# A change to a kernel

A Trainium2 kernel in Tile. Each change is traced through the code before it is run; then its result is given, and at the end why.

## The inputs

From the reference program:

~~~python
D_MODEL = 2048
BATCH = 1
SEQ = 256
DEPTH = 2
CHUNK = 64
EPS = 1e-6
NEG_INF = -1e30
ROPE_THETA = 500000.0
N_HEADS_A = 8
HEAD_DIM = 128
ROT_DIM = HEAD_DIM // 4
N_IDX_HEADS = 8
IDX_DIM = 64
IDX_ROT_DIM = IDX_DIM // 4
TOPK_MAX = 256
Q_BLOCK = 128
WIDTH_A = N_HEADS_A * HEAD_DIM
WIDTH_B = D_MODEL // 4
SSM_GROUP = 16
N_SSM_GROUPS = WIDTH_B // SSM_GROUP
SSM_STATE = 64
WIDTH_C = D_MODEL // 4
POOL_WINDOWS = (2, 4, 8, 16)
POOL_GROUP = WIDTH_C // 4
N_BRANCH = 3
D_FF = 5504
CONV_WIDTH = 3
Q_W = WIDTH_A
K_W = HEAD_DIM
V_W = HEAD_DIM
QI_W = N_IDX_HEADS * IDX_DIM
KI_W = IDX_DIM
WI_W = N_IDX_HEADS
U_W = WIDTH_B
P_W = WIDTH_C
IN_SPLITS = (Q_W, Q_W + K_W, Q_W + K_W + V_W, Q_W + K_W + V_W + QI_W,
             Q_W + K_W + V_W + QI_W + KI_W, Q_W + K_W + V_W + QI_W + KI_W + WI_W,
             Q_W + K_W + V_W + QI_W + KI_W + WI_W + U_W)
D_IN = Q_W + K_W + V_W + QI_W + KI_W + WI_W + U_W + P_W
kernel_name = "chunk_causal_hybrid_dsa_s5_pool_convffn"
~~~

The reference program's inputs, by name, type and shape:

~~~text
x: float32 [1, 256, 2048]
c: float32 [1, 2048]
positions: int32 [1, 256]
w_ada: float32 [2, 2048, 12288]
b_ada: float32 [2, 12288]
g_norm1: float32 [2, 2048]
g_norm2: float32 [2, 2048]
w_in: float32 [2, 2048, 2888]
g_q: float32 [2, 128]
g_k: float32 [2, 128]
a_re: float32 [2, 32, 64]
a_im: float32 [2, 32, 64]
b_re: float32 [2, 32, 64, 16]
b_im: float32 [2, 32, 64, 16]
c_re: float32 [2, 32, 16, 64]
c_im: float32 [2, 32, 16, 64]
d_skip: float32 [2, 512]
log_dt: float32 [2, 32]
w_glu: float32 [2, 512, 512]
w_pool: float32 [2, 4, 128, 128]
pool_scale: float32 [2, 512]
p_a: float32 [2, 1024, 2048]
p_b: float32 [2, 512, 2048]
p_c: float32 [2, 512, 2048]
w_gate: float32 [2, 3, 2048, 2048]
b_gate: float32 [2, 3, 2048]
w_out: float32 [2, 2048, 2048]
w_up: float32 [2, 2048, 11008]
conv_w: float32 [2, 3, 5504]
conv_b: float32 [2, 5504]
w_down: float32 [2, 5504, 2048]
~~~

## The kernel

This version passes the check below. Parts that the changes do not touch are left out, as marked.

~~~python
import math
from contextlib import ExitStack
from types import SimpleNamespace
import numpy as np
import concourse.bass as bass
import concourse.tile as tile
from concourse import mybir
F32 = mybir.dt.float32
F32R = mybir.dt.float32r
I32 = mybir.dt.int32
AF = mybir.ActivationFunctionType
OP = mybir.AluOpType
AX = mybir.AxisListType
PSUM = bass.MemoryType.PSUM
DEPTH = 2
D = 2048
T = 256
KT = D // 128
H = 8
HI = 8
DI = 64
WB = 512
DFF = 5504
FT = DFF // 128
FA = 22
TOPK = 64
EPS = 1e-6
NEG = -1e30
MARK = -3e38
OFF = -2e38
SCALE = 128 ** -0.5
WINDOWS = (2, 4, 8, 16)
KVW = 64 + 8 + 128 + 128
SLOT = 1024
NRAW, NHI, NLO, NADA, APRE = 4, 4, 3, 4, 4
FREE = "free"
_P, _Q = {}, {}
# ... lines 38 to 44 left out
PW = sum(w for _, w in _P.values())
QW = sum(w for _, w in _Q.values())
C_ID, C_ONE, C_FREQ, C_POOL, C_SEL = 0, 128, 256, 272, 336
CW = 337
def _parts(value, bits, n):
    out, rest = [], value
    for _ in range(n - 1):
        e = math.floor(math.log2(abs(rest)))
        q = 2.0 ** (e - bits + 1)
        p = math.floor(rest / q) * q
        out.append(p)
        rest -= p
    return out + [float(np.float32(rest))]
FREQ = (500000.0 ** (-np.arange(16) * (2.0 / 32))).astype(np.float32)
PIO2 = _parts(math.pi / 2, 12, 4)
LN2 = _parts(math.log(2.0), 14, 2)
MAGIC = 1.5 * 2.0 ** 23
FIRST = 48
ADA_PLAN = ((0, 18), (8, 34), (18, 50), (30, 66), (48, 66), (140, 128), (204, 160), (296, 192), (460, 296), (580, 320), (670, 356), (770, 384))
ADA = [(0, [(1, t), (0, t)], 2 if t < 4 else 4, True) for t in (0, 2, 4, 8, 12)]
# ... lines 65 to 70 left out
EARLY = ("oa", "big8", "qiT", "u", "m2k0", "m2k1", "pt0", "pt1")
class Unit:
    def __init__(self, nk, rhs, evac, after=None, full=False):
        self.nk, self.rhs, self.evac, self.full = nk, rhs, evac, full
        self.cnt, self.ps, self.bank = 0, None, None
        self.after, self.before = after, False
        if after:
            after.before = True
class Pools:
    def __init__(self, early, late):
        self.early, self.late = early, late
    def tile(self, shape, dtype, name, tag, bufs=1):
        pool = self.early if tag in EARLY else self.late
        return pool.tile(shape, dtype, name=name, tag=tag, bufs=bufs)
class Kernel:
    def __init__(self, ctx, tc, a):
        self.tc, self.nc, self.a = tc, tc.nc, a
        nc = self.nc
        self.cpool = ctx.enter_context(tc.tile_pool(name="cpool", bufs=1))
        self.spool = ctx.enter_context(tc.tile_pool(name="spool", bufs=1))
        self.hpool = ctx.enter_context(tc.tile_pool(name="hpool", bufs=1))
        self.epool = ctx.enter_context(tc.tile_pool(name="epool", bufs=1))
        self.psum = ctx.enter_context(tc.tile_pool(name="psum", bufs=1, space=PSUM))
        self.slots = []
# ... lines 95 to 100 left out
        self.raw, self.hi, self.lo = {}, {}, {}
        self.slot_no = 0
        self.ada_tiles, self.ada_next, self.ada_on_pe = {}, 0, True
        dpool = ctx.enter_context(tc.tile_pool(name="dpool", bufs=1, space=bass.MemoryType.DRAM))
        self.x_save = dpool.tile([128, KT, T], F32, name="x_save")
        ctx.enter_context(tc.manual_schedule())
    @staticmethod
    def size(ap):
        n = 1
        for s in ap.shape[1:]:
            n *= s
        return n
    def tt(self, out, a, b, op):
        self.credit -= 0.069 + 1.04e-3 * self.size(out)
        self.nc.vector.tensor_tensor(out, a, b, op=op)
    def stt(self, out, a, s, b, op0, op1):
        self.credit -= (0.069 if isinstance(s, float) else 0.13) + 1.04e-3 * self.size(out)
        self.nc.vector.scalar_tensor_tensor(out, a, s, b, op0=op0, op1=op1)
    def ts(self, out, a, s1, s2, op0, op1=None):
        self.credit -= 0.069 + 0.7e-3 * self.size(out)
        if op1 is None:
            self.nc.vector.tensor_scalar(out, a, s1, None, op0=op0)
        else:
            self.nc.vector.tensor_scalar(out, a, s1, s2, op0=op0, op1=op1)
    def vcopy(self, out, a):
        self.credit -= 0.069 + 0.7e-3 * self.size(out)
        self.nc.vector.tensor_copy(out, a)
    def act(self, out, a, func, bias=0.0, scale=1.0, accum_out=None):
        self.acredit -= 0.2 + 0.833e-3 * self.size(out)
        if accum_out is None:
            self.nc.scalar.activation(out, a, func, bias=bias, scale=scale)
        else:
            self.nc.scalar.activation(out, a, func, bias=bias, scale=scale, accum_out=accum_out)
    def mm(self, out, lhsT, rhs, start=True, stop=True):
        self.nc.tensor.matmul(out, lhsT, rhs, start=start, stop=stop)
    def spawn(self, gen, provides=(), low=False):
        (self.low if low else self.tasks).append((gen, provides))
    def spawn_evac(self, gen):
        self.fresh.append(gen)
    def step_evacs(self):
        for g in list(self.evacs):
            try:
                next(g)
            except StopIteration:
                self.evacs.remove(g)
        self.evacs += self.fresh
        self.fresh = []
    def step_task(self, t, force=False):
        while force or (self.credit > 0 and self.acredit > -1.0):
            try:
                if next(t[0]) is None:
                    return
            except StopIteration:
                (self.tasks if t in self.tasks else self.low).remove(t)
                return
    def step(self):
        self.step_evacs()
        for t in list(self.low):
            self.step_task(t, force=self.ada_on_pe)
        for t in list(self.tasks):
            self.step_task(t)
    def require(self, *keys):
        for key in keys:
            n = 0
            while key not in self.done:
                self.step_evacs()
                for t in self.tasks + self.low:
                    if key[0] in t[1] or n > 20:
                        self.step_task(t, force=True)
                n += 1
                assert n < 1000, key
    def finish(self):
        self.slot_no += 10000
        while self.tasks or self.low or self.evacs or self.fresh:
            self.step_evacs()
            for t in self.tasks + self.low:
                self.step_task(t, force=True)
        self.slot_no -= 10000
    def wait_for(self, *keys):
        for key in keys:
            while key not in self.done:
                yield None
    def bank(self):
        i = self.banks.pop(0)
        return i, self.psum.tile([128, 512], F32, name=f"b{i}", tag=f"b{i}")
    def take_bank(self, left=None):
        while len(self.banks) <= (self.left if left is None else left):
            yield None
        return self.bank()
    def free_bank(self, i):
        if i is not None:
            self.banks.append(i)
    def mm_bank(self):
        n = 0
        while not self.banks:
            self.step_evacs()
            n += 1
            if n > 20:
                for t in self.tasks:
                    self.step_task(t, force=True)
            assert n < 1000
        return self.bank()
    def freeing(self, gen, banks):
        for v in gen:
            if v == FREE:
                self.banks += banks
                banks = []
            else:
                yield v
        self.banks += banks
    def fold(self, ps, tile):
        if ps.shape[1] == T:
            return ps
        x = tile()
        self.act(x, ps[:, T:], AF.Copy)
        yield None
        self.tt(x, x, ps[:, :T], OP.add)
        yield FREE
        yield None
        return x
    def add_scaled(self, x, ps, scale):
        for i in range(ps.shape[1] // T):
            self.stt(x, ps[:, i * T:(i + 1) * T], scale, x, OP.mult, OP.add)
    def fold_tile(self, tag, bufs):
        return lambda: self.epool.tile([128, T], F32, name="fo", tag=tag, bufs=bufs)
    def stream(self, slots, pre=None):
        n = len(self.slots)
        for src, emit in slots:
            self.slots.append(SimpleNamespace(src=src, w=src.shape[1], emit=emit, pre=pre))
            pre = None
        return n
    def block_slots(self, src, blocks):
        assert src.shape[0] == -(-len(blocks) // 8)
        parts = [blocks[i:i + 8] for i in range(0, len(blocks), 8)]
        return [(src[p, :, :len(bl) * 128], self.block_emitter(bl)) for p, bl in enumerate(parts)]
    def stream_blocks(self, src, blocks, pre=None):
        return self.stream(self.block_slots(src, blocks), pre)
    def block_emitter(self, bl):
        def emit(hi, lo):
            for j, (u, k) in enumerate(bl):
                self.block(u, k, hi[:, j * 128:(j + 1) * 128], lo[:, j * 128:(j + 1) * 128])
        return emit
    def block(self, u, k, hi, lo):
        x = u.rhs(k)
        first, last = u.cnt == 0, u.cnt == u.nk - 1
        u.cnt += 1
        if first:
            if u.after:
                ps = u.after.bank[1]
            else:
                u.bank = self.mm_bank()
                ps = u.bank[1]
            u.ps = ps if u.full else ps[:, T:] if u.after else ps[:, :T]
        ps = u.ps
        if u.full:
            self.nc.tensor.matmul(ps, hi, x, start=first, stop=False, skip_group_check=True)
            self.nc.tensor.matmul(ps[:, T:], lo, x[:, :T], start=False, stop=last, skip_group_check=True)
            if last:
                self.spawn_evac(self.freeing(u.evac(ps), [u.bank[0]]))
            return
        ops = [(hi, x[:, :T]), (lo, x[:, :T]), (hi, x[:, T:])]
        if not first:
            ops.reverse()
        shared = bool(u.after or u.before)
        for i, (w, r) in enumerate(ops):
            self.nc.tensor.matmul(ps, w, r, start=first and i == 0 and not u.after,
                                  stop=last and i == 2 and not u.before, skip_group_check=shared)
        if last:
            self.spawn_evac(self.freeing(u.evac(ps), [] if u.before else [(u.after or u).bank[0]]))
    def fetch(self, s):
        if s < len(self.slots):
            o = self.slots[s]
            self.raw[s] = self.spool.tile([128, SLOT], F32, name="raw", tag="raw", bufs=NRAW)
            self.nc.sync.dma_start(self.raw[s][:, :o.w], o.src)
    def make_hi(self, s):
        if s < len(self.slots):
            o = self.slots[s]
            self.hi[s] = self.spool.tile([128, SLOT], F32R, name="whi", tag="whi", bufs=NHI)
            self.act(self.hi[s][:, :o.w], self.raw[s][:, :o.w], AF.Copy)
    def make_lo(self, s):
        if s < len(self.slots):
            o = self.slots[s]
            self.lo[s] = self.spool.tile([128, SLOT], F32R, name="wlo", tag="wlo", bufs=NLO)
            self.tt(self.lo[s][:, :o.w], self.raw.pop(s)[:, :o.w], self.hi[s][:, :o.w].bitcast(F32), OP.subtract)
            self.fetch(s + NRAW)
    def run_stream(self):
        n = len(self.slots)
        for s in range(n):
# ... lines 289 to 291 left out
            self.make_lo(s + NLO - 1)
            if o.pre:
                o.pre()
            o.emit(self.hi.pop(s), self.lo.pop(s))
            self.credit = max(min(self.credit + 2.6 * o.w / SLOT, 2.0), -2.0)
# ... lines 297 to 299 left out
    def start_stream(self):
        for s in range(NHI - 1):
            self.make_hi(s)
        for s in range(NLO - 1):
            self.make_lo(s)
    def exp(self, pool, out, x, w):
        tmp = pool.tile([128, 6, w], F32, name="ftmp", tag="prod")
# ... lines 307 to 335 left out
    def sincos(self, pool, sin, cos, x, w):
        tmp = pool.tile([128, 7, w], F32, name="ftmp", tag="prod")
# ... lines 338 to 386 left out
    def ada_fetch(self, upto):
        while self.ada_next < upto:
            i = self.ada_next
            pool, bufs = self.ada_ring if i < 64 and i % (NADA + APRE) < APRE else (self.cpool, NADA)
            t = pool.tile([128, 1024], F32, name="adaw", tag="adaw", bufs=bufs)
            self.nc.sync.dma_start(t, self.a["w_ada"][i])
            self.ada_tiles[i] = t
            self.ada_next += 1
    def ada_group(self, i0, l, chunks, wt, on_pe, ahead, last):
        def mine(i, n):
            self.ada_fetch(min(i + n, last))
            return [self.ada_tiles.pop(i + j) for j in range(n)]
        m = len(chunks)
# ... lines 400 to 415 left out
        else:
            for g in range(m):
                acc = self.cpool.tile([128, 512], F32, name="acc", tag="acc", bufs=1)
# ... lines 419 to 442 left out
        acc = self.cpool.tile([128, 512], F32, name="acc", tag="acc", bufs=1)
# ... lines 444 to 457 left out
    def ada_columns(self, acc, wt):
        b, ps = yield from self.take_bank()
        for j in range(wt):
            self.nc.tensor.transpose(ps[:, j * 128:(j + 1) * 128], acc[:, j * 128:(j + 1) * 128], self.ident)
        yield None
        return b, ps[:, :128 * wt].rearrange("p (j s) -> p j s", j=wt)
    def ada_done(self, l, part, t, x):
        n = x.shape[1]
        ts = slice(16 * part + t, 16 * part + t + n)
        self.tt(self.mod[l][:, ts], x, self.vec(l, "b_ada")[:, ts], OP.add)
        self.done |= {("mod", l, part, t + j) for j in range(n)}
    def ada_task(self, lo, hi, ahead, last):
        i = sum(2 * wt * len(chunks) for _, chunks, wt, _ in ADA[:lo])
        for l, chunks, wt, on_pe in ADA[lo:hi]:
            yield from self.ada_group(i, l, chunks, wt, on_pe, ahead, last)
            i += 2 * wt * len(chunks)
    def ada_early(self, n):
        return n > np.interp(self.slot_no, *zip(*ADA_PLAN))
    def load_lvecs(self, l):
        self.lvecs = self.cpool.tile([128, QW], F32, name="lvecs", tag="lvecs", bufs=1)
        self.nc.scalar.dma_start(self.lvecs, self.a["lvecs"][l])
    def need_mod(self, l, part):
        self.slot_no += 10000
        self.require(*[("mod", l, part, t) for t in range(KT)])
        self.slot_no -= 10000
    def vec(self, l, name):
        if name in _P:
            o, w = _P[name]
            return self.vecs[:, l, o:o + w]
        o, w = _Q[name]
        return self.lvecs[:, o:o + w]
    def sq_acc(self, x, n):
        sq = self.epool.tile([128, T], F32, name="sq", tag="sq", bufs=3)
        self.act(sq, x, AF.Square)
        yield None
        if n == 0:
            self.sqa = self.cpool.tile([128, T], F32, name="sqa", tag="sqa", bufs=1)
            self.vcopy(self.sqa, sq)
        elif n < KT - 1:
            self.tt(self.sqa, self.sqa, sq, OP.add)
        else:
            self.sql = sq
    def rstd_row(self):
        b, ps = self.mm_bank()
        for i, x in enumerate((self.sqa, self.sql)):
            for j in range(2):
                self.nc.tensor.matmul(ps[:, 256 + j:257 + j], x[:, j * 128:(j + 1) * 128], self.ones[:, :1],
                                      start=i + j == 0, stop=i + j == 2, skip_group_check=True)
        v = self.cpool.tile([128, 2], F32, name="rv", tag="rv", bufs=2)
        self.ts(v, ps[:, 256:258], 1.0 / D, EPS, OP.mult, OP.add)
        self.rsqrt(v, v, 2)
        for j in range(2):
            self.mm(ps[:, j * 128:(j + 1) * 128], v[:, j:j + 1].to_broadcast([128, 128]), self.ident)
        return b, ps
    def rsqrt(self, out, v, w):
        self.nc.gpsimd.tensor_tensor(out, v, self.mhalf.to_broadcast([128, w]), op=OP.pow)
    def norm(self, l, which, x):
        b, ps = self.rstd_row()
        rs = self.epool.tile([128, T], F32, name="rs", tag="rs", bufs=1)
        self.act(rs, ps[:, :T], AF.Copy)
        sh, sc = (0, 1) if which == 1 else (3, 4)
        self.hn = SimpleNamespace(
            l=l, x=x, rs=rs, first=(b, ps[:, :T]), sh=sh, sc=sc, n=0, gain=self.vec(l, "g1" if which == 1 else "g2"),
            g=self.cpool.tile([128, KT], F32, name="gsc", tag="gsc", bufs=2),
            h=self.hpool.tile([128, KT, 2 * T], F32R, name="h", tag="h", bufs=1))
    def hrhs(self, k):
        o = self.hn
        while o.n < min(k + 4, KT):
# ... lines 526 to 534 left out
            ts = [self.epool.tile([128, T], F32, name="nt", tag="nt", bufs=3) for _ in ks]
# ... lines 536 to 546 left out
    def wide_slots(self, src, unit):
        npc, _, per, w = src.shape
        return [(src[p].rearrange("p k w -> p (k w)"), self.wide_emitter(unit, p * per, per, w)) for p in range(npc)]
    def wide_emitter(self, unit, k0, n, w):
        per = 4 if unit.acc else KT
        def emit(hi, lo):
            if k0 % per == 0:
                unit.banks, unit.ps = zip(*[self.mm_bank() for _ in range(2)])
            for i in range(n):
                k = k0 + i
                x = self.hrhs(k)
                wh, wl = hi[:, i * w:(i + 1) * w], lo[:, i * w:(i + 1) * w]
                for t in range(2):
                    ps = unit.ps[t][:, :w]
                    xh = x[:, t * 128:(t + 1) * 128]
                    xl = x[:, T + t * 128:T + (t + 1) * 128]
                    self.mm(ps, xh, wh, start=k % per == 0, stop=False)
                    self.mm(ps, xh, wl, start=False, stop=False)
                    self.mm(ps, xl, wh, start=False, stop=k % per == per - 1)
            if (k0 + n) % per == 0:
                if unit.acc:
                    self.spawn_evac(self.partial(unit, k0 // per, unit.ps, unit.banks, w))
                else:
                    self.spawn_evac(unit.evac(unit.ps, unit.banks))
        return emit
    def partial(self, unit, c, ps, banks, w):
        for t in range(2):
            self.add_up(unit.acc[t][:, :w], ps[t][:, :w], c)
            self.free_bank(banks[t])
        if c == 3:
            yield from unit.evac(unit.acc, (None, None))
    def add_up(self, acc, ps, c):
        if c:
            self.tt(acc, acc, ps, OP.add)
        else:
            self.act(acc, ps, AF.Copy)
    def rope(self, x, nh, half, t):
        c, s = (self.cosq, self.sinq) if half == 16 else (self.cosi, self.sini)
        w = 2 * half
        pa = self.mx.tile([128, nh, w], F32, name="ra", tag="ra", bufs=1)
        pb = self.mx.tile([128, nh, w], F32, name="rb", tag="rb", bufs=1)
        def bc(tab, lo, hi):
            return tab[:, t, lo:hi].unsqueeze(1).to_broadcast([128, nh, hi - lo])
        self.tt(pa, x[:, :, 0:w], bc(c, 0, w), OP.mult)
        self.tt(pb[:, :, 0:half], x[:, :, half:w], bc(s, 0, half), OP.mult)
        self.tt(pb[:, :, half:w], x[:, :, 0:half], bc(s, half, w), OP.mult)
        self.tt(x[:, :, 0:w], pa, pb, OP.add)
    def evac_qi(self, ps, banks):
        st = self.st
        st.qiT = self.mx.tile([128, 4, T], F32, name="qiT", tag="qiT")
        xs = []
        for t in range(2):
            x = self.mx.tile([128, 8, DI], F32, name="qi", tag=f"m2k{t}")
# ... lines 600 to 614 left out
    def evac_kv(self, ps, banks):
        st = self.st
        mx = self.mx
        st.kT = mx.tile([128, T], F32, name="kT", tag="kT")
        st.kiT = mx.tile([128, T], F32, name="kiT", tag="kiT")
        st.v = mx.tile([128, 2, 128], F32, name="v", tag="v")
        st.wi = mx.tile([128, 2, HI], F32, name="wi", tag="wi")
        k = mx.tile([128, 2, 128], F32, name="k", tag="k")
        ki = mx.tile([128, 2, 2, DI], F32, name="ki", tag="ki")
        ss = mx.tile([128, 2], F32, name="ssk", tag="ssk")
# ... lines 625 to 649 left out
    def evac_q(self, c):
        def gen(ps, banks):
            st = self.st
            yield from self.wait_for(("q", st.l, 0) if c else ("qi", st.l))
            if c == 0:
                st.qT = self.mx.tile([128, H, T], F32, name="qT", tag="big8")
            ss = self.mx.tile([128, 2, 4], F32, name="ssq", tag="ssq", bufs=2)
            xs = []
            for t in range(2):
                x = self.mx.tile([128, 4, 128], F32, name="q", tag=f"m2k{t}")
# ... lines 660 to 682 left out
    def index_task(self, t):
        st, mx = self.st, self.mx
        l = st.l
        yield from self.wait_for(("qi", l), ("kv", l))
        nk = 128 * (t + 1)
        per = 512 // nk
        sc = mx.tile([128, nk], F32, name="isc", tag=f"isc{t}")
        order = [h for r in range(2) for h in range(r, HI, 2)]
        for g in range(HI // per):
# ... lines 692 to 699 left out
            rl = mx.tile([128, 512], F32, name="rl", tag=f"pt{t}")
# ... lines 701 to 712 left out
        wk = [mx.tile([128, nk], F32, name="wk", tag=f"wk{i}{t}") for i in range(2)]
        m8 = mx.tile([128, 8], F32, name="m8", tag=f"m8{t}")
# ... lines 715 to 724 left out
        st.bias[t] = sc
        self.done.add(("idx", l, t))
    def attention_task(self, part):
        st, mx, l = self.st, self.mx, self.st.l
# ... lines 729 to 731 left out
        if st.oa is None:
            st.oa = mx.tile([128, H, 2 * T], F32R, name="oa", tag="oa")
        for t in range(2):
# ... lines 735 to 737 left out
            for g in range(part, H // per, 2):
# ... lines 739 to 745 left out
                lg = mx.tile([128, per, nk], F32, name="lg", tag=f"m2k{part}")
                mxv = mx.tile([128, 3, per], F32, name="mxv", tag=f"mxv{part}")
# ... lines 748 to 762 left out
                pt = mx.tile([128, t + 1, per, 128], F32, name="pt", tag=f"pt{part}")
# ... lines 764 to 785 left out
    def evac_copy(self, name, j, dst, tag, c=None):
        def gen(ps):
            if getattr(self.st, dst, None) is None:
                setattr(self.st, dst, self.mx.tile([128, 4, T], F32, name=dst, tag=tag))
            x = getattr(self.st, dst)[:, j]
            if ps.shape[1] == T:
                self.add_up(x, ps, c)
            else:
                yield from self.fold(ps, lambda: x)
            if c in (None, 3):
                self.done.add((name, self.st.l, j))
            return
            yield
        return gen
    def move_p(self):
        st = self.st
        yield from self.wait_for(("qk", st.l, 0), ("qk", st.l, 1), *[("pa", st.l, j) for j in range(4)])
        st.p = self.mx.tile([128, 4, T], F32, name="p", tag="qiT")
        for j in range(4):
            self.act(st.p[:, j], st.pa[:, j], AF.Copy)
            self.done.add(("p", st.l, j))
        yield 1
    def s5_prepare(self, l, mx):
        st = self.p5 = SimpleNamespace()
        def t(name, w=16):
            pool = self.cpool if name in ("r", "sn", "cs", "nsn") else mx
            return pool.tile([128, w], F32, name=name, tag="s_" + name, bufs=1)
        cp = [mx.tile([128, 16, 32], F32, name="cp", tag="cp", bufs=2) for _ in range(2)]
# ... lines 814 to 824 left out
        st.r, st.sn, st.cs = r, sn, cs
        st.nsn = t("nsn", 128)
        self.ts(st.nsn, sn, -1.0, None, OP.mult)
        st.e0 = self.cpool.tile([128, 16, 2, 16], F32, name="e0", tag="e0", bufs=1)
        u1 = mx.tile([128, 16, 8], F32, name="e0a", tag="e0a")
# ... lines 830 to 841 left out
        are, aim = self.vec(l, "a_re"), self.vec(l, "a_im")
# ... lines 843 to 860 left out
        st.cc = self.cpool.tile([128, 2, 16, 32], F32, name="cc", tag="cc", bufs=1)
        tmp = mx.tile([128, 16, 32], F32, name="ctmp", tag="e0t")
# ... lines 863 to 873 left out
    def s5_tables(self, pair):
        p5 = self.p5
        tbs = [self.mx.tile([128, 2, T], F32, name="tb", tag="tb", bufs=2) for _ in pair]
        prs = self.mx.tile([128, 2, 2, 128], F32, name="pr", tag="prod", bufs=2)
# ... lines 878 to 890 left out
    def s5_task(self):
        st, mx, l = self.st, self.mx, self.st.l
        yield from self.wait_for(("p5", l))
        p5 = self.p5
        for j in range(4):
            bp = mx.tile([128, 2, 128], F32, name="bp", tag="bp", bufs=2)
            self.nc.gpsimd.dma_start(bp, self.a["b_ssm"][l, :, j])
            yb, yp = yield from self.take_bank()
            for i0 in (0, 2):
# ... lines 900 to 902 left out
                for i in (i0, i0 + 1):
                    b, ps = yield from self.take_bank()
                    bus.append((b, ps.rearrange("p (c t) -> p c t", c=2)))
                for c in range(2):
                    for i, (b, bu) in zip((i0, i0 + 1), bus):
# ... lines 908 to 910 left out
                for i, tb, (b, bu) in zip((i0, i0 + 1), tbs, bus):
                    p = mx.tile([128, 4, T], F32, name="prod", tag="prod", bufs=2)
                    ps.append(p)
                    self.tt(p[:, 0:2], bu, tb[:, 0:2], OP.mult)
                    self.tt(p[:, 2:4], bu, tb[:, ::-1], OP.mult)
# ... lines 916 to 928 left out
                    yield 1
                for n, (ci, qi) in enumerate(((0, 0), (0, 1), (1, 3), (1, 2))):
                    for i, p in zip((i0, i0 + 1), ps):
                        self.mm(yp[32 * i:32 * i + 32, :T], p5.cc[:, ci, 4 * j + i, :], p[:, qi], start=n == 0,
# ... lines 933 to 935 left out
            g, g2 = (self.epool.tile([128, T], F32, name="yt", tag="sq", bufs=3) for _ in range(2))
# ... lines 937 to 947 left out
        st.yh = mx.tile([128, 4, 2 * T], F32R, name="yh", tag="big8")
        yield from self.split([(st.u[:, j], st.yh[:, j, :T], st.yh[:, j, T:], None) for j in range(4)])
        self.done.add(("y", l))
    def split(self, parts):
        for i in range(len(parts) + 1):
            if i < len(parts):
                x, hi, _, _ = parts[i]
                self.act(hi, x, AF.Copy)
            if i > 0:
                x, hi, lo, key = parts[i - 1]
                self.tt(lo, x, hi.bitcast(F32), OP.subtract)
                if key:
                    self.done.add(key)
                yield 1
    def evac_glu(self, n):
        def gen(ps):
            st = self.st
            if n == 0:
                st.ob = self.mx.tile([128, 4, 2 * T], F32R, name="ob", tag="oa")
            t = self.epool.tile([128, T], F32, name="e1", tag=("sq", "nt")[n % 2], bufs=3)
            self.act(t, ps, AF.Tanh, scale=0.25)
            yield None
            self.stt(st.u[:, n], t, 1.0, st.u[:, n], OP.add, OP.mult)
            self.act(st.ob[:, n, :T], st.u[:, n], AF.Copy, scale=0.25)
            yield None
            self.stt(st.ob[:, n, T:], st.u[:, n], 0.25, st.ob[:, n, :T].bitcast(F32), OP.mult, OP.subtract)
            self.done.add(("ob", st.l, n))
        return gen
    def pool_task(self):
        st, mx, l = self.st, self.mx, self.st.l
        wps = []
        for g, win in enumerate(WINDOWS):
            yield from self.wait_for(("p", l, g))
            wps.append(mx.tile([128, 128], F32, name="wp", tag="wp", bufs=4))
# ... lines 982 to 984 left out
            while m < win:
                nx = self.epool.tile([128, T], F32, name="pw", tag="nt", bufs=3)
# ... lines 987 to 997 left out
        st.oc = mx.tile([128, 4, 2 * T], F32R, name="oc", tag="big8")
        pss = []
        for g in range(4):
            if g % 2 == 0:
                b, ps = yield from self.take_bank()
            pss.append((b, ps[:, g % 2 * T:][:, :T]))
            self.mm(pss[g][1], wps[g], st.p[:, g])
        yield None
        sc = self.vec(l, "pool_scale")
        for g, (_, ps) in enumerate(pss):
            self.act(st.oc[:, g, :T], ps, AF.Copy, scale=sc[:, g:g + 1])
        yield None
        for g, (b, ps) in enumerate(pss):
            self.stt(st.oc[:, g, T:], ps, sc[:, g:g + 1], st.oc[:, g, :T].bitcast(F32), OP.mult, OP.subtract)
            if g % 2:
                self.free_bank(b)
        self.done.add(("oc", l))
    def evac_gate(self, br, n):
        def gen(ps):
            st = self.st
            if br == 2:
                t = st.m[:, n]
            elif br == 1 and 8 <= n < 12:
                if n == 8:
                    st.th4 = self.mx.tile([128, 4, T], F32, name="th4", tag="qiT")
                t = st.th[br, n] = st.th4[:, n - 8]
            else:
                t = st.th[br, n] = self.epool.tile([128, T], F32, name="th", tag="th", bufs=8)
            x = yield from self.fold(ps, lambda: t)
            self.act(t, x, AF.Tanh, bias=st.bgh[:, 16 * br + n:16 * br + n + 1], scale=0.5)
            self.done.add(("th", st.l, br, n))
        return gen
    def evac_proj(self, br, n):
        def gen(ps):
            st = self.st
            x = yield from self.fold(ps, self.fold_tile("nt", 3))
            yield from self.wait_for(("th", st.l, br, n))
            if br == 2:
                self.stt(st.m[:, n], st.m[:, n], 1.0, x, OP.add, OP.mult)
            else:
                th = st.th.pop((br, n))
                self.stt(th, th, 1.0, x, OP.add, OP.mult)
                self.tt(st.m[:, n], st.m[:, n], th, OP.add)
            self.done.add(("m", br, st.l, n))
        return gen
    def layer(self, l):
        a = self.a
        st = SimpleNamespace(l=l, th={}, u=None, p=None, oa=None, bias={})
        hrhs = self.hrhs
        def start_mixer():
            if l > 0:
                self.require(*[("x", l - 1, n) for n in range(KT)])
                self.load_lvecs(l)
                self.norm(l, 1, self.x)
            self.left = 0
            self.st = st
        def open_mixer():
# ... lines 1055 to 1060 left out
            self.mx.late = self.mxs.enter_context(self.tc.tile_pool(name=f"mb{l}", bufs=1))
            if l == 0:
                self.spawn(self.move_p(), ("p",))
            st.bgh = self.mx.tile([128, 48], F32, name="bgh", tag="bgh")
            self.ts(st.bgh, self.vec(l, "b_gate"), 0.5, None, OP.mult)
            self.spawn(self.pool_task(), ("oc",))
            for t in range(2):
                self.spawn(self.index_task(t), ("idx", "qk"))
            for part in range(2):
                self.spawn(self.attention_task(part), ("oa", "lg", "oc"))
            self.spawn(self.s5_task(), ("y",))
        u_order = [(j, k) for k in range(KT) for j in range(4)]
        def narrow(c, name, acc):
            units = []
            for j in range(4):
                units.append(Unit(4, hrhs, self.evac_copy(name, j, acc, "u", c), after=units[-1] if j % 2 else None))
            src = a["w_u" if name == "u" else "w_p"][l, 2 * c:2 * c + 2]
            return self.block_slots(src, [(units[j], k) for j, k in u_order[16 * c:16 * c + 16]])
        def start_layer():
            start_mixer()
            part = self.mx.tile([128, 4, 2, 512], F32, name="part", tag="oa")
            for i in range(3):
                wide[i].acc = [part[:, i, t] for t in range(2)]
            wide[3].acc = [self.mx.tile([128, 512], F32, name="part", tag=f"pt{t}") for t in range(2)]
            st.pa = part[:, 3].rearrange("p t (j q) -> p (t j) q", q=T)
        wide = [SimpleNamespace(evac=e, acc=l == 0)
                for e in (self.evac_q(0), self.evac_q(1), self.evac_qi, self.evac_kv)]
        sq0, sq1, si, sk = (self.wide_slots(a[n][l], u) for n, u in zip(("w_q0", "w_q1", "w_qi", "w_kv"), wide))
        if l == 0:
            for c in range(4):
                r = slice(2 * c, 2 * c + 2)
                su = narrow(c, "u", "u")
                n = self.stream([s for i in range(2) for s in (su[i], si[r][i], sk[r][i])]
                                + sq0[r] + sq1[r] + narrow(c, "pa", "pa"), start_layer if c == 0 else None)
            self.slots[n + 1].pre = open_mixer
        else:
            units = []
            for j in range(4):
                units.append(Unit(KT, hrhs, self.evac_copy("u", j, "u", "u"), after=units[-1] if j % 2 else None))
            su = self.block_slots(a["w_u"][l], [(units[j], k) for j, k in u_order])
            for c in range(4):
                r = slice(2 * c, 2 * c + 2)
                self.stream(su[r] + si[r] + sk[r], start_mixer if c == 0 else None)
            self.slots[-5].pre = open_mixer
            self.stream(sq0 + sq1)
        def pool_projection():
            bl = []
            for j in range(4):
                u = Unit(KT, hrhs, self.evac_copy("p", j, "p", "qiT"), full=True)
                bl += [(u, k) for k in range(KT)]
            self.stream_blocks(a["w_p"][l], bl, pre=lambda: self.require(("qk", l, 0), ("qk", l, 1)))
        def src(attr, *keys):
            def rhs(k):
                self.require(*keys)
                return getattr(st, attr)[:, k]
            return rhs
        def gates(br, ns, pre=None):
            bl = []
            for n in ns:
                u = Unit(KT, hrhs, self.evac_gate(br, n), full=True)
                bl += [(u, k) for k in range(KT)]
            i0 = 16 * br + ns[0]
            self.stream_blocks(a["w_gate"][l, 2 * i0:2 * (i0 + len(ns))], bl, pre=pre)
        def proj(br, name, nk, rhs, ns, pre=None):
            bl = []
            for n in ns:
                u = Unit(nk, rhs, self.evac_proj(br, n), full=nk >= 8)
                bl += [(u, k) for k in range(nk)]
            p0 = ns[0] * nk // 8
            self.stream_blocks(a[name][l, p0:p0 + len(ns) * nk // 8], bl, pre=pre)
        def alloc_m():
            st.m = self.hpool.tile([128, KT, T], F32, name="m", tag="xm", bufs=1)
        every = list(range(KT))
        gates(2, every[:8], pre=alloc_m)
        if l > 0:
            pool_projection()
        gates(2, every[8:])
        oa = src("oa", ("oa", l, 0), ("oa", l, 1))
        if l == 0:
            gates(0, every[:8])
        proj(2, "p_c", 4, src("oc", ("oc", l)), every)
        if l == 0:
            proj(0, "p_a", 8, oa, every[:8])
        for g in range(0 if l else 4, 8):
            ns = every[2 * g:2 * g + 2]
            gates(0, ns)
            proj(0, "p_a", 8, oa, ns)
        def yrhs(k):
            self.require(("y", l))
            return st.yh[:, k]
        def obrhs(k):
            self.require(("ob", l, k))
            return st.ob[:, k]
        units = [Unit(4, yrhs, self.evac_glu(n)) for n in range(4)]
        gates(1, every[:10])
        self.stream_blocks(a["w_glu"][l], [(u, k) for u in units for k in range(4)])
        gates(1, every[10:12])
        proj(1, "p_b", 4, obrhs, every[:4])
        gates(1, every[12:])
        proj(1, "p_b", 4, obrhs, every[4:], pre=lambda: self.spawn(self.split_task(st), ("mh", "split")))
        def load_x():
            self.require(("split", l))
            self.x = self.hpool.tile([128, KT, T], F32, name="x", tag="xm", bufs=1)
            srcx = a["xT"] if l == 0 else self.x_save
            for g in range(4):
                self.nc.gpsimd.dma_start(self.x[:, 4 * g:4 * g + 4], srcx[:, 4 * g:4 * g + 4])
            self.need_mod(l, 2)
            gt = self.cpool.tile([128, KT], F32, name="gth", tag="gth", bufs=1)
            self.ts(gt, self.mod[l][:, 32:48], 0.5, None, OP.mult)
            st.gth = gt
        def mrhs(k):
            self.require(("mh", l, k))
            return st.mh[:, k]
        units = [Unit(KT, mrhs, self.evac_out(st, n), full=True) for n in range(KT)]
        order = self.out_order()
        bl = [(units[n], k) for n, k in order]
        n = self.stream_blocks(a["w_out"][l], bl)
        self.slots[n + 1].pre = load_x
        def open_ffn():
            self.require(*[("x1", l, n) for n in range(KT)])
            self.mxs.close()
            self.fx = ExitStack()
            self.fp = self.fx.enter_context(self.tc.tile_pool(name=f"fp{l}", bufs=1))
            self.norm(l, 2, self.x)
            st.hid = {}
        def hidrhs(k):
            self.require(("hid", l, k))
            return st.hid[k]
        ups = []
        for i in range(FT):
            p = SimpleNamespace(i=i)
            ua = Unit(KT, hrhs, self.evac_a(st, p), full=True)
            ub = Unit(KT, hrhs, self.evac_b(st, p), full=True)
            ups.append((ua, ub))
        def up(lo, hi, pre=None):
            bl = [(ups[i][e], k) for i, e, k in self.up_order(lo, hi)]
            return self.stream_blocks(a["w_up"][l, 4 * lo:4 * hi], bl, pre=pre)
        def down(lo, hi, name, final):
            units = [Unit(hi - lo, hidrhs, self.evac_down(st, n, final), full=True) for n in range(KT)]
            self.stream_blocks(a[name][l], [(units[n], k) for n, k in self.down_order(lo, hi)],
                               pre=lambda: self.need_mod(l, 5))
        def prepare():
            if l + 1 < DEPTH:
                self.spawn(self.s5_prepare(l + 1, self.fp), ("p5",))
        up(0, FA + 1, pre=open_ffn)
        n = len(self.slots)
        down(0, FA, "w_down_a", False)
        self.slots[n + 1].pre = prepare
        up(FA + 1, FT)
        down(FA, FT, "w_down_b", True)
    @staticmethod
    def out_order():
        o = [(n, k) for ks in (range(12), range(12, KT)) for n in range(4) for k in ks]
        return o + [(n, k) for n in range(4, KT) for k in range(KT)]
    @staticmethod
    def up_order(lo, hi):
        o = [(i, e, k) for k in range(KT) for i in (lo, lo + 1) for e in range(2)] if lo == 0 else []
        return o + [(i, e, k) for i in range(lo + (2 if o else 0), hi) for k in range(KT) for e in range(2)]
    @staticmethod
    def down_order(lo, hi):
        late = hi - 2
        o = [(n, k) for n in (0, 1) for k in range(lo, late)]
        o += [(n, k) for n in (0, 1) for k in range(late, hi)]
        return o + [(n, k) for n in range(2, KT) for k in range(lo, hi)]
    def split_task(self, st):
        l = st.l
        st.mh = self.hpool.tile([128, KT, 2 * T], F32R, name="mh", tag="h", bufs=1)
        for n in range(0, KT, 4):
            yield from self.wait_for(*[("m", 1, l, n + i) for i in range(4)])
            yield from self.split([(st.m[:, k], st.mh[:, k, :T], st.mh[:, k, T:], ("mh", l, k))
                                   for k in range(n, n + 4)])
        self.done.add(("split", l))
    def evac_out(self, st, n):
        def gen(ps):
            self.add_scaled(self.x[:, n], ps, st.gth[:, n:n + 1])
            yield FREE
            yield from self.sq_acc(self.x[:, n], n)
            self.done.add(("x1", st.l, n))
        return gen
    def evac_a(self, st, p):
        def gen(ps):
            l, i = st.l, p.i
            cw = self.vec(l, "conv_w")
            x = self.fp.tile([128, T], F32, name="fa", tag="fa", bufs=2)
            p.t = self.fp.tile([128, T], F32, name="ft", tag="ft", bufs=3)
            p.th = self.fp.tile([128, T], F32, name="fth", tag="fth", bufs=3)
            yield from self.fold(ps, lambda: x)
            self.act(p.t, x, AF.Identity, scale=cw[:, 3 * i + 2:3 * i + 3], bias=self.vec(l, "conv_b")[:, i:i + 1])
            yield None
            self.stt(p.t[:, 1:], x[:, :T - 1], cw[:, 3 * i + 1:3 * i + 2], p.t[:, 1:], OP.mult, OP.add)
            self.stt(p.t[:, 2:], x[:, :T - 2], cw[:, 3 * i:3 * i + 1], p.t[:, 2:], OP.mult, OP.add)
            self.act(p.th, p.t, AF.Tanh, scale=0.5)
            p.stage = True
        return gen
    def evac_b(self, st, p):
        def gen(ps):
            l, i = st.l, p.i
            x = yield from self.fold(ps, self.fold_tile("th", 8))
            while not getattr(p, "stage", False):
                yield None
            yield None
            hid = self.fp.tile([128, 2 * T], F32R, name="hid", tag="hid", bufs=23)
            self.stt(p.th, p.th, 1.0, p.t, OP.add, OP.mult)
            self.tt(p.t, p.th, x, OP.mult)
            self.act(hid[:, :T], p.t, AF.Copy, scale=0.5)
            yield None
# ... lines 1267 to 1270 left out
    def evac_down(self, st, n, final):
        def gen(ps):
            l = st.l
            self.add_scaled(self.x[:, n], ps, self.mod[l][:, 80 + n:81 + n])
            yield FREE
            if final:
                dst = self.a["out"] if l == DEPTH - 1 else self.x_save
                self.nc.gpsimd.dma_start(dst[:, n], self.x[:, n])
                if l < DEPTH - 1:
                    yield from self.sq_acc(self.x[:, n], n)
                self.done.add(("x", l, n))
        return gen
    def run(self):
        nc, a = self.nc, self.a
        self.const = self.cpool.tile([128, CW], F32, name="const")
        self.vecs = self.cpool.tile([128, DEPTH, PW], F32, name="vecs")
        cin = self.cpool.tile([128, KT], F32, name="cin")
        posi = self.cpool.tile([128, 2], I32, name="posi")
# ... lines 1289 to 1295 left out
        self.mhalf = self.cpool.tile([128, 1], F32, name="mhalf")
        nc.vector.memset(self.mhalf, -0.5)
        self.mod = [self.cpool.tile([128, 96], F32, name=f"mod{l}") for l in range(DEPTH)]
        self.cact = self.cpool.tile([128, KT], F32, name="cact")
# ... lines 1300 to 1304 left out
        self.x = self.hpool.tile([128, KT, T], F32, name="x", tag="xm", bufs=1)
# ... lines 1306 to 1309 left out
        pre = self.fx.enter_context(self.tc.tile_pool(name="pre", bufs=1))
# ... lines 1311 to 1327 left out
    def open_early(self, l):
        self.mxs = ExitStack()
        self.mx = Pools(self.mxs.enter_context(self.tc.tile_pool(name=f"ma{l}", bufs=1)), None)
    def first_ada(self):
        yield from self.ada_task(0, 2, APRE + NADA, 16)
        yield from self.ada_task(2, 5, APRE + NADA, 64)
        while ("open", 0) not in self.done:
            yield None
        self.ada_fetch(64 + NADA)
        for _ in range(6):
            yield None
        yield from self.ada_task(5, len(ADA), NADA, DEPTH * 192)
    def rope_tables(self, pre, posi):
        c = self.cpool
        posf = pre.tile([128, 2], F32, name="posf")
        self.vcopy(posf, posi)
        ang, sn, cs = (pre.tile([128, 2, 16], F32, name=n) for n in ("ang", "sn", "cs"))
# ... lines 1345 to 1349 left out
        self.cosq, self.sinq = (c.tile([128, 2, 32], F32, name=n) for n in ("cosq", "sinq"))
        self.cosi, self.sini = (c.tile([128, 2, 16], F32, name=n) for n in ("cosi", "sini"))
# ... lines 1352 to 1356 left out
def _layout(w, order):
    k, n = w.shape
    b = w.reshape(k // 128, 128, n // 128, 128).transpose(0, 2, 1, 3)
    ks = np.array([o[0] for o in order])
    ns = np.array([o[1] for o in order])
    x = b[ks, ns]
    npc = -(-len(order) // 8)
    if npc * 8 != len(order):
        x = np.concatenate([x, np.zeros((npc * 8 - len(order), 128, 128), w.dtype)])
    return np.ascontiguousarray(x.reshape(npc, 8, 128, 128).transpose(0, 2, 1, 3).reshape(npc, 128, 1024))
def _nmajor(w):
    k, n = w.shape
    return _layout(w, [(i, j) for j in range(n // 128) for i in range(k // 128)])
def _wide(w, per):
    n = w.shape[1]
    npc = -(-KT // per)
    x = w.reshape(KT, 128, n)
    if npc * per != KT:
        x = np.concatenate([x, np.zeros((npc * per - KT, 128, n), w.dtype)])
    return np.ascontiguousarray(x.reshape(npc, per, 128, n).transpose(0, 2, 1, 3))
def _ada(w, chunks, wt, by_k):
    w = w.reshape(KT, 128, 6, 2048)
    x = np.stack([w[:, :, part, 128 * t:128 * (t + wt)] for part, t in chunks])
    x = x.transpose(1, 0, 2, 3) if by_k else x
    return x.reshape(-1, 8 // wt, 128, 128 * wt).transpose(0, 2, 1, 3).reshape(-1, 128, 1024)
def _cols(v):
    return v.reshape(-1, 128).T
# ... lines 1384 to 1400 left out
        vecs.append(np.concatenate([v[n] for n in _P], axis=1))
        lvecs.append(np.concatenate([v[n] for n in _Q], axis=1))
# ... lines 1403 to 1426 left out
    def per_layer(fn, x):
        return np.stack([fn(x[l]) for l in range(DEPTH)])
# ... lines 1429 to 1441 left out
    for n, lo, hi in (("w_down_a", 0, FA), ("w_down_b", FA, FT)):
        o[n] = per_layer(lambda x: _layout(x, [(k, n) for n, k in Kernel.down_order(lo, hi)]), i["w_down"])
    return {k: np.ascontiguousarray(v) for k, v in o.items()}
def program(arrays):
    import concourse.bacc as bacc
    nc = bacc.Bacc("TRN2", target_bir_lowering=False, num_devices=1)
    a = {n: nc.dram_tensor("in_" + n, v.shape, mybir.dt.from_np(v.dtype), kind="ExternalInput").ap()
         for n, v in arrays.items()}
    a["out"] = nc.dram_tensor("out", (128, KT, T), F32, kind="ExternalOutput").ap()
    with tile.TileContext(nc) as tc, ExitStack() as ctx:
        Kernel(ctx, tc, a).run()
    return nc
def kernel(**inputs):
    from concourse.bass_utils import run_bass_kernel_spmd
    arrays = _arrays(inputs)
    nc = program(arrays)
    r = run_bass_kernel_spmd(nc, [{"in_" + n: v for n, v in arrays.items()}], core_ids=[0])
    y = r.results[0]["out"]
    return np.ascontiguousarray(y.transpose(1, 0, 2).reshape(D, T).T)[None]
~~~

## The check

Each version is built for the chip and then run in the instruction-level simulator with its race detector on. The run must end, and the outputs must be finite and agree with the reference within bounds. A version can fail by a data race, a semaphore race, a deadlock, NaN or inf, wrong values, a read of memory that it has not written, or a refusal by the build. The simulator fills memory that was never written with NaN and refuses most reads of bytes that still belong to an earlier tile. Tile gives a tile its slot at its first write; tiles of one tag take their slots in the order in which the code first writes them, while other ready work may be reordered; a deadlock over slots is found when the kernel is built.

## Change 1, to the kernel above

~~~diff
--- before.py
+++ after.py
@@ -238,7 +238,24 @@
     def block_emitter(self, bl):
         def emit(hi, lo):
             for j, (u, k) in enumerate(bl):
-                self.block(u, k, hi[:, j * 128:(j + 1) * 128], lo[:, j * 128:(j + 1) * 128])
+                if not u.full:
+                    self.block(u, k, hi[:, j * 128:(j + 1) * 128], lo[:, j * 128:(j + 1) * 128])
+            later = []
+            for j, (u, k) in enumerate(bl):
+                if u.full:
+                    x = u.rhs(k)
+                    if u.cnt == 0:
+                        u.bank = self.mm_bank()
+                        u.ps = u.bank[1]
+                    self.nc.tensor.matmul(u.ps, hi[:, j * 128:(j + 1) * 128], x, start=u.cnt == 0, stop=False,
+                                          skip_group_check=True)
+                    u.cnt += 1
+                    later.append((u, j, x, u.cnt == u.nk))
+            for u, j, x, last in later:
+                self.nc.tensor.matmul(u.ps[:, T:], lo[:, j * 128:(j + 1) * 128], x[:, :T], start=False, stop=last,
+                                      skip_group_check=True)
+                if last:
+                    self.spawn_evac(self.freeing(u.evac(u.ps), [u.bank[0]]))
         return emit
     def block(self, u, k, hi, lo):
         x = u.rhs(k)
@@ -250,14 +267,8 @@
             else:
                 u.bank = self.mm_bank()
                 ps = u.bank[1]
-            u.ps = ps if u.full else ps[:, T:] if u.after else ps[:, :T]
+            u.ps = ps[:, T:] if u.after else ps[:, :T]
         ps = u.ps
-        if u.full:
-            self.nc.tensor.matmul(ps, hi, x, start=first, stop=False, skip_group_check=True)
-            self.nc.tensor.matmul(ps[:, T:], lo, x[:, :T], start=False, stop=last, skip_group_check=True)
-            if last:
-                self.spawn_evac(self.freeing(u.evac(ps), [u.bank[0]]))
-            return
         ops = [(hi, x[:, :T]), (lo, x[:, :T]), (hi, x[:, T:])]
         if not first:
             ops.reverse()
@@ -1021,6 +1032,10 @@
                 if n == 8:
                     st.th4 = self.mx.tile([128, 4, T], F32, name="th4", tag="qiT")
                 t = st.th[br, n] = st.th4[:, n - 8]
+            elif br == 1 and 12 <= n < 14:
+                if n == 12:
+                    st.th2 = self.mx.tile([128, 2, T], F32, name="th2", tag="m2k0")
+                t = st.th[br, n] = st.th2[:, n - 12]
             else:
                 t = st.th[br, n] = self.epool.tile([128, T], F32, name="th", tag="th", bufs=8)
             x = yield from self.fold(ps, lambda: t)
@@ -1152,11 +1167,11 @@
             self.require(("ob", l, k))
             return st.ob[:, k]
         units = [Unit(4, yrhs, self.evac_glu(n)) for n in range(4)]
-        gates(1, every[:10])
+        gates(1, every[:12])
         self.stream_blocks(a["w_glu"][l], [(u, k) for u in units for k in range(4)])
-        gates(1, every[10:12])
+        gates(1, every[12:14])
         proj(1, "p_b", 4, obrhs, every[:4])
-        gates(1, every[12:])
+        gates(1, every[14:])
         proj(1, "p_b", 4, obrhs, every[4:], pre=lambda: self.spawn(self.split_task(st), ("mh", "split")))
         def load_x():
             self.require(("split", l))
~~~

### Trace

1. Hunks in the diff's order.
 - Hunk 1, `block_emitter`: non-full blocks still go to `block`. Full blocks get a first loop (rhs, bank, hi matmul over 512 columns) and a second loop over `later` (lo matmul into `u.ps[:, T:]`, evac spawn). It touches bank tags `b{i}`, the hi/lo weight slots, and `u.cnt`, `u.ps`, `u.bank`.
 - Hunk 2, `block`: the full branch goes and the `u.ps` choice is simplified.
 - Hunk 3, `evac_gate`: for br 1, n = 12 and 13 take halves of a new `th2` [128, 2, T], tag `m2k0`, in place of tag `th`.
 - Hunk 4, stream order for br 1: gates 0..11, glu, gates 12..13, p_b 0..3, gates 14..15, p_b 4..15.

2. Can one slot mix full and non-full units, so that the first loop reorders blocks? Each `block_slots` call cuts its own list by eights. Full lists are gates, `pool_projection`, p_a (`full=nk >= 8`, nk = 8), w_out, up and down. Non-full lists are u and pa, p_c and p_b (nk = 4) and glu. No list mixes the two kinds, so the first loop reorders none against the other; by `if not u.full`, `block` never receives a full unit and its lost branch is not needed.

3. Accumulation in a gates unit: nk = 16, so two slots.
 - Slot one: cnt 0..7. The hi matmul at cnt 0 has `start=u.cnt == 0`, writing all 512 columns and clearing that bank's bits. Hi for k = 1..7 accumulate, then eight lo matmuls with `start=False` add to columns 256..511.
 - Slot two: hi k = 8..15, then lo. The last tuple holds `u.cnt == u.nk`, 16 == 16, taken after the increment, so `stop` falls on that unit's final lo.
 - Could a lo land before its start matmul? No: the start is traced in the first loop of the same or an earlier slot, and the Trainium skill's tensor page says that MATMULs start and complete in program order. The products are the same as before; only the order of the sum differs.

4. Several units in one slot. `up` with lo == 0 has four units open, k-major: slot 0 holds k = 0, 1 for each, slot 7 holds k = 14, 15. Four `mm_bank` calls give four banks. Would one unit's start clear another's bits? The clear is limited to the bank holding the output, by the skill's PSUM page, and each unit owns a whole [128, 512] bank. Later pairs (ua, ub) take four slots with two banks. Closed.

5. Mid-slot change of unit: `down_a` has nk = 22, hi = 22, late = 20. Blocks 0..19 are n = 0, 20..39 are n = 1, 40..41 finish n = 0, 42..43 finish n = 1, and 44..47 start n = 2. Slot 5 therefore takes a third bank before the evacs of units 0 and 1 are spawned, where earlier code spawned them first. Can `mm_bank` stall for ever? Down units hold at most three banks here. Earlier evacs free theirs through `step_evacs`; the down evac yields FREE straight after `add_scaled`. The bank list is set in lines left out, but `up` already opens four units at once, and banks from the preceding up units are freed after `fold`; evac progress there needs nothing from this slot. A middle slot such as blocks 64..71 (n = 2 ends at 65, n = 3 starts at 66) holds two. The last slot, 344..351, is only n = 15. In w_out, 48 blocks open units 0..3 over six slots; the next two slots only finish them, and later units take two whole slots. No stall follows from the printed code.

6. Does a rhs in the first loop wait for an evac now spawned only after that loop? `hidrhs` requires ("hid", l, k), from up units. up(0, 23) is 23·2·16 = 736 blocks, 92 whole slots, all before down. `mrhs` needs m from the p_b stream, `oa` needs attention tasks, and `hrhs` needs no evac of the same stream. No key comes from the unit's own slot.

7. Tile lifetimes. x is stored in the tuple as a slice of h, oa, mh or hid, not looked up again. hid has 23 buffers: hid 0..22 live, and down_a is 352 blocks = 44 whole slots, so every lo read of hid 0..21 is traced before evac_b of unit 23 writes a new hid. For weights, `make_lo(s + NLO - 1)` comes before emit(s): lo s, s+1, s+2 fit NLO = 3, and lo s is last read within emit(s), as before. A bank's tag is reused only after FREE, and FREE follows a spawn placed after the last lo. Evac order is also kept: `later` runs by j, so down unit 0 is spawned before unit 1, and `sq_acc` still meets n = 0 first.

8. `th2`, tag `m2k0`. Size is 2·256·4 = 2048 bytes; `q` is 4·128·4 = 2048 and `qi` 8·64·4 = 2048, so the slot does not grow. The tag is in EARLY, one buffer. Who may still hold the slot? qi, q, and `lg` of attention part 0. p_a's rhs requires ("oa", l, 0) and ("oa", l, 1), and every p_a stream precedes gates of br 1, for both layers. The body of `attention_task` is partly left out; its key name marks the finished oa, which needs lg's softmax to have been issued. No printed allocation of `m2k0` comes later in the layer. Closed.

9. Contents of `th2`. n = 12's unit ends two slots before n = 13's, and its generator enters first, so `st.th2` exists when n = 13 indexes it. Each half is fully written by `fold` (`self.act(x, ps[:, T:], AF.Copy)`) and then tanh, before evac_proj 12 or 13 reads it after `wait_for(("th", ...))`. The last use is in the final p_b stream; `mxs.close()` sits behind ("x1", ...), which needs mh and hence those m values. Operands are fp32 SBUF and PSUM on ScalarE and VectorE, the same kinds as `th4`.

10. The `th` ring of 8 under the new order. n = 0..7 fill it, 8..11 lie in `th4`, 12..13 in `th2`. Gates 14 and 15 then need two slots while p_b 0..3, streamed before them, has popped four. Could gate 14's evac be traced before those reads? p_b 0..3 end two or more slots before unit 14 ends, and their evacs have no fold wait since `ps.shape[1] == T`. The ring carries less load than with gates 12..15.

11. Moved stream. w_gate starts: i0 = 16, 28, 30, rows 2·i0 with lengths 24, 4, 4; these tile 32..63 without gap, matching the 16·len/8 slots that the assert wants. `th4` in `qiT` gets n = 10, 11 earlier, after p was consumed for oc, which p_c required. Glu still has four slots of gates between it and p_b, so `ob` evacs keep their spacing and `obrhs` enforces the order anyway. The slot total is unchanged, so `ADA_PLAN` positions and the `pre` hooks, set by indices outside this region, do not move.

12. Weighing: no fault was met. The riskiest new access is the first write of `th2` into the `m2k0` slot after `lg`; it closes with `oa = src("oa", ("oa", l, 0), ("oa", l, 1))`, required by p_a before any br 1 gate. Next is the bank taken before a finishing unit's evac in down, closed by the three-bank count. The forecast is that the version passes.

Verdict before the run: it passes the check (chance of passing: 88 in 100).

### Result

The version passed the check. It also gave the right result on a Trainium2 chip.

## Why change 1 passed

A near version deadlocked:

~~~text
DeadlockException: Deadlock detected!
Tile x_6956 (needed by I-6957, InstDMACopy from kernel.py::1183) is waiting for a slot of tag 'xm' of pool 'hpool' (bufs=1); all of that tag's slots are held by m_2202.
Tile mh_6643 (needed by I-6644, InstActivation from kernel.py::131) is waiting for a slot of tag 'h' of pool 'hpool' (bufs=1); all of that tag's slots are held by h_181.
Tile raw_6656 (needed by I-6657, InstDMACopy from kernel.py::285) is waiting for a slot of tag 'raw' (without tag= or offset=, a tile's tag is its name) of pool 'spool' (bufs=4); all of that tag's slots are held by raw_6518, raw_6555, raw_6591, raw_6613.
[cut]
~~~

From that version to this one:

~~~diff
--- before.py
+++ after.py
@@ -1172,8 +1172,6 @@
         gates(1, every[12:14])
         proj(1, "p_b", 4, obrhs, every[:4])
-        gates(1, every[14:15])
-        proj(1, "p_b", 4, obrhs, every[4:8], pre=lambda: self.spawn(self.split_task(st), ("mh", "split")))
-        gates(1, every[15:])
-        proj(1, "p_b", 4, obrhs, every[8:])
+        gates(1, every[14:])
+        proj(1, "p_b", 4, obrhs, every[4:], pre=lambda: self.spawn(self.split_task(st), ("mh", "split")))
         def load_x():
             self.require(("split", l))
~~~

The rule is in the message and code. `mh` and the mixer's `h` share tag "h" with `bufs=1`, so the first write of `mh` needs every matmul that reads `h` to be finished. The last readers before `mh` are the gates, through `hrhs`.

The near version put `pre=lambda: self.spawn(self.split_task(st), ("mh", "split"))` on p_b 4..7, ahead of `gates(1, every[15:])`. `split_task` waits for only four m keys before its first write, so `self.act(hi, x, AF.Copy)` into `mh` can be issued while gate 15 still has to read `h`. The message shows this: `mh_6643`, an InstActivation, waits for `h_181`. The likely cycle is this: `tc.manual_schedule()` makes each engine issue its instructions in the order written, so a weight cast (`make_hi` or `make_lo`) queued behind that write, or behind the subtract in `split` that needs it, cannot run, and gate 15's matmuls lack weights. The four held `raw` slots fit that. `x_6956` waiting for `m_2202` is likely downstream, since `split` still has to read `m`.

Here `gates(1, every[14:])` streams both last gates before the p_b slot that carries the hook. `run_stream` calls `o.pre()` only after their `emit` calls, so every gate read of `h` and its weight casts are issued before `mh` is written. Likewise the passing kernel ran `gates(1, every[12:])` first.

The trace in hindsight. The forecast was right, but no step tested the shared slot of `h` and `mh`, the place the near version broke. Steps 3 to 9 closed the matmul reordering and `th2`; their slot, bank and byte counts recount correctly.

Step 11 is false at "`pre` hooks, set by indices outside this region": the `split_task` hook is a `pre=` argument of the last p_b call, inside the region. Its position does stay, 36 slots after the br 1 gates begin, before (20+2+4+2+8) and after (24+2+4+2+4).

Step 8 rested on left-out lines of `attention_task`, and step 5 on an unseen bank list. The result settles both doubts, with the bank reordering and `th2`, for this build and chip run.

To carry over. When a change reorders streamed work around a `pre` hook that spawns a task, find the single-buffer tag which that task writes first, and check that every read of the tag's previous tile, with the weight casts it needs, is issued before that first write, by the place of the hook or by the keys that the task waits for.
